# A change to a kernel

A Trainium2 kernel in Tile. Each change is traced through the code before it is run; then its result is given, and at the end why.

## The inputs

From the reference program:

~~~python
D_MODEL = 2048
BATCH = 1
SEQ = 1024
DEPTH = 1
CHUNK = 64
EPS = 1e-6
D_A = D_MODEL // 2
A_HEADS = 8
A_DK = D_A // A_HEADS
A_DV = D_A // A_HEADS
D_B = D_MODEL // 2
CONV_W = 3
N_BRANCH = 2
IN_SIZES = (D_A, D_A, D_A, D_A, D_B, D_B, D_B, D_B)
IN_COLS = sum(IN_SIZES)
kernel_name = "hgrn2_shortconv_gated_hybrid"
_drawn_inputs = setup_inputs
def setup_inputs(seed: int = 0) -> dict:
    key = jax.random.key(seed)
    ks = jax.random.split(key, 16)
    f32 = jnp.float32
    nrm = lambda k, shape, scale: (jax.random.normal(k, shape, f32) * scale)
    return {
        "x": nrm(ks[0], (BATCH, SEQ, D_MODEL), 1.0),
        "c": nrm(ks[1], (BATCH, D_MODEL), 1.0),
        "w_ada": nrm(ks[2], (DEPTH, D_MODEL, 3 * D_MODEL), D_MODEL ** -0.5),
        "b_ada": nrm(ks[3], (DEPTH, 3 * D_MODEL), 0.02),
        "g_pre": 1.0 + nrm(ks[4], (DEPTH, D_MODEL), 0.02),
        "w_in": nrm(ks[5], (DEPTH, D_MODEL, IN_COLS), D_MODEL ** -0.5),
        "lb_logits": nrm(ks[6], (DEPTH + 1, D_A), 0.1),
        "g_head_a": 1.0 + nrm(ks[7], (DEPTH, A_DV), 0.02),
        "conv_w": nrm(ks[8], (DEPTH, CONV_W, D_B), CONV_W ** -0.5),
        "conv_b": nrm(ks[9], (DEPTH, D_B), 0.02),
        "w_up_a": nrm(ks[10], (DEPTH, D_A, D_MODEL), D_A ** -0.5),
        "w_up_b": nrm(ks[11], (DEPTH, D_B, D_MODEL), D_B ** -0.5),
        "w_merge": nrm(ks[12], (DEPTH, D_MODEL, N_BRANCH * D_MODEL), D_MODEL ** -0.5),
        "b_merge": nrm(ks[13], (DEPTH, N_BRANCH * D_MODEL), 0.02),
        "w_o": nrm(ks[14], (DEPTH, D_MODEL, D_MODEL), D_MODEL ** -0.5),
        "g_post": 1.0 + nrm(ks[15], (DEPTH, D_MODEL), 0.02),
    }
def setup_inputs(seed=0):
    import zlib
    import numpy as np
    out = dict(_drawn_inputs(seed))
    spreads = {}
    factors = {'g_pre': 3.018,
     'lb_logits': 3.998,
     'g_head_a': 64.0,
     'conv_b': 37.842,
     'b_merge': 8.0,
     'g_post': 14.766}
    for name, (base, spread) in spreads.items():
        noise = np.random.default_rng([zlib.crc32(name.encode()), seed]).standard_normal(out[name].shape)
        drawn = base * np.exp(spread * noise) if base else spread * noise
        out[name] = __import__('jax').numpy.asarray(drawn.astype(out[name].dtype))
    for name, factor in factors.items():
        out[name] = (out[name] * factor).astype(out[name].dtype)
    return out
~~~

## The kernel

This version passes the check below. Parts that the changes do not touch are left out, as marked.

~~~python
from contextlib import ExitStack
import concourse.bass as bass
import concourse.tile as tile
from concourse import mybir
from concourse.masks import make_identity
from concourse._compat import with_exitstack
F32 = mybir.dt.float32
F32R = mybir.dt.float32r
U8 = mybir.dt.uint8
AF = mybir.ActivationFunctionType
ALU = mybir.AluOpType
AX = mybir.AxisListType
P = 128
S = 1024
D = 2048
KT = D // P
HS = 512
NH = 8
CH = 64
EPS = 1e-6
@with_exitstack
def tile_hgrn2_shortconv_block(
# ... lines 23 to 26 left out
):
# ... lines 28 to 30 left out
    out = out[0]
    w_ada_v = w_ada[0].rearrange("(k p) (t e) -> p k t e", p=P, t=3)
    halves_v = lambda w: w[0].rearrange("(g two p) e -> p two g e", p=P, two=2)
    w_in_v, w_merge_v = halves_v(w_in), halves_v(w_merge)
    w_up_a_v, w_up_b_v = halves_v(w_up_a), halves_v(w_up_b)
    w_o_v = w_o[0].rearrange("(g two p) (q c e) -> p two g q c e", p=P, two=2, q=2, c=2)
    const = ctx.enter_context(tc.tile_pool(name="const", bufs=1))
    wp = ctx.enter_context(tc.tile_pool(name="wp", bufs=2))
    big = ctx.enter_context(tc.tile_pool(name="big", bufs=38, side="right"))
    dram = ctx.enter_context(tc.tile_pool(name="dram", bufs=1, space=bass.MemoryType.DRAM))
    psum = ctx.enter_context(tc.tile_pool(name="psum", bufs=4, space=bass.MemoryType.PSUM))
    NU = 48
    u_scr = [dram.tile([P, 3, HS], F32, name=f"u_scr{i}") for i in range(NU)]
    s_scr = [dram.tile([P, 2, S], F32, name=f"s_scr{i}") for i in range(NU)]
    hb_scr = [[dram.tile([P, S], F32, name=f"hb_scr{p}_{g}") for g in range(8)] for p in range(3)]
    y_scr = [dram.tile([P, S], F32, name=f"y_scr{i}") for i in range(16)]
    g_scr = [dram.tile([P, S], F32, name=f"g_scr{i}") for i in range(32)]
    pb_scr = [dram.tile([P, S], F32, name=f"pb_scr{i}") for i in range(16)]
    m_scr = [dram.tile([P, S], F32, name=f"m_scr{i}") for i in range(16)]
    t_scr = [[dram.tile([P, S], F32, name=f"t{n}_scr{i}") for i in range(8)] for n in range(4)]
    gg_scr = dram.tile([P, D], F32, name="gg_scr")
    def ps(tag, name):
        return psum.tile([P, HS], F32, tag=tag, name=name)
    def bigt(dt, name):
        return big.tile([P, S], dt, tag="big", name=name)
    def pair(name):
        return big.tile([P, 2, HS], F32R, tag="big", name=name)
    const.tile([P, 32], F32, name="pad")
    ident = const.tile([P, P], F32, name="ident")
    make_identity(nc, ident)
    rows_c = const.tile([16, P], F32, name="rows_c")
    nc.scalar.dma_start(out=rows_c, in_=c[0].rearrange("(n p) -> n p", p=P))
    rows_a = const.tile([80, P], F32, name="rows_a")
    rows_b = const.tile([49, P], F32, name="rows_b")
# ... lines 65 to 72 left out
    eps_t = const.tile([P, 1], F32, name="eps_t")
    nc.vector.memset(eps_t, EPS)
    ones = const.tile([P, P], F32, name="ones")
    nc.vector.memset(ones, 1.0)
    pc = ps("aux", "pc")
    nc.tensor.transpose(out=pc[:, 0:16], in_=rows_c, identity=ident[0:16, 0:16])
    c_act = const.tile([P, 16], F32, name="c_act")
    nc.scalar.activation(out=c_act, in_=pc[:, 0:16], func=AF.Exp, scale=-1.0)
    nc.vector.tensor_scalar(out=c_act, in0=c_act, scalar1=1.0, scalar2=None, op0=add)
    nc.vector.reciprocal(out=c_act, in_=c_act)
    nc.vector.tensor_mul(out=c_act, in0=pc[:, 0:16], in1=c_act)
    cols = const.tile([P, 80 + 49], F32, name="cols")
    nc.tensor.transpose(out=pc[:, 16:96], in_=rows_a, identity=ident[0:80, 0:80])
    nc.tensor.transpose(out=pc[:, 96:145], in_=rows_b, identity=ident[0:49, 0:49])
    nc.vector.tensor_copy(out=cols, in_=pc[:, 16:145])
    gpre_c = cols[:, 0:16]
    bshift_c = cols[:, 16:32]
    bscale_c = cols[:, 32:48]
    bm_c = cols[:, 48:80]
    cw_c = cols[:, 80:104]
    cb_c = cols[:, 104:112]
    gh_c = cols[:, 128:129]
    ones_r = const.tile([P, P], F32R, name="ones_r")
    nc.vector.tensor_copy(out=ones_r, in_=ones)
    ss = const.tile([P, 8, 2], F32, name="ss")
    rr = const.tile([P, 8], F32, name="rr")
    lo_h, hi_h = slice(0, HS), slice(HS, S)
    halves = [lo_h, hi_h]
    def mm3(o, ah, al, bh, bl, first, last, pin=False):
        mm = nc.tensor.matmul(o, ah, bh, start=first, stop=False, skip_group_check=True)
        if pin:
            tc.keep_in_program_order(mm)
        nc.tensor.matmul(o, ah, bl, start=False, stop=False, skip_group_check=True)
        nc.tensor.matmul(o, al, bh, start=False, stop=last, skip_group_check=True)
    def split_w(raw, shape=(8, P), out_t=None):
        if out_t is None:
            out_t = [wp.tile([P, *shape], F32R, tag=t, name=t) for t in ("w_hi", "w_lo")]
        hi, lo = out_t
        nc.scalar.copy(out=hi, in_=raw)
        nc.vector.tensor_sub(out=lo, in0=raw, in1=hi.bitcast(F32))
        return hi, lo
    def split_h(t, raw, eng):
        eng(out=t[:, 0], in_=raw)
        nc.vector.tensor_sub(out=t[:, 1], in0=raw, in1=t[:, 0].bitcast(F32))
    STAGES = ("p1", "p6", "p2", "p7", "p5", "p4", "p3")
    def factor(stage, he, ho, tmp):
        b11, b12, b21, b22 = he[:, lo_h], he[:, hi_h], ho[:, lo_h], ho[:, hi_h]
        v = nc.vector
        if stage == "p1":
            return b11
        if stage == "p6":
            v.tensor_sub(out=b11, in0=b12, in1=b11)
            t = tmp()
            v.tensor_sub(out=t, in0=b22, in1=b11)
            v.tensor_sub(out=b12, in0=b22, in1=b12)
            return t
        if stage == "p2":
            return b21
        if stage == "p7":
            return b12
        if stage == "p5":
            return b11
        if stage == "p4":
            t = tmp()
            v.tensor_sub(out=t, in0=b22, in1=b11)
            v.tensor_sub(out=b21, in0=t, in1=b21)
            return b21
        return b22
    def product(o, w, f, more=False, pin=False, gs=None):
        n = len(f)
        for g in gs or range(n):
            mm3(o, w[0][:, g], w[1][:, g], f[g][:, 0], f[g][:, 1], g == 0 and not more, g == n - 1, pin)
    ph_pool = tc.tile_pool(name="ph0", bufs=2)
    ph = ph_pool.__enter__()
    xrow = [[None] * 2 for _ in range(8)]
    xT = [None] * KT
    def load_x(si):
        for q in range(2):
            t = bigt(F32, f"x_{si}_{q}")
            nc.sync.dma_start(out=t, in_=x[si * P:(si + 1) * P, q * S:(q + 1) * S])
            xrow[si][q] = t
    def norm_x(si):
        for q in range(2):
            xq = xrow[si][q]
            junk = wp.tile([P, S], F32, tag="raw", name="junk", bufs=5)
            if q:
                nc.scalar.activation(out=junk, in_=xq, func=AF.Square, accum_out=ss[:, si, q:q + 1])
            else:
                nc.vector.scalar_tensor_tensor(out=junk, in0=xq, scalar=1.0, in1=xq, op0=mult, op1=mult, accum_out=ss[:, si, q:q + 1])
        rs = rr[:, si:si + 1]
        nc.vector.tensor_add(out=rs, in0=ss[:, si, 0:1], in1=ss[:, si, 1:2])
        nc.scalar.activation(out=rs, in_=rs, func=AF.Sqrt, scale=1.0 / D, bias=eps_t)
        nc.vector.reciprocal(out=rs, in_=rs)
        if si % 2:
            nc.vector.tensor_scalar(out=xrow[si][1], in0=xrow[si][1], scalar1=rs, scalar2=None, op0=mult)
        else:
            nc.scalar.activation(out=xrow[si][1], in_=xrow[si][1], func=AF.Copy, scale=rs)
        nc.gpsimd.tensor_scalar(out=xrow[si][0], in0=xrow[si][0], scalar1=rs, scalar2=0.0, op0=mult, op1=add)
    def transpose_x(hf):
        for k in range(KT):
            p = ps("mm", "px")
            for st in range(4):
                nc.tensor.transpose(out=p[:, st * P:(st + 1) * P],
                                    in_=xrow[hf * 4 + st][k // 8][:, (k % 8) * P:(k % 8 + 1) * P], identity=ident)
            if hf == 0:
                xT[k] = bigt(F32, f"xT_{k}")
            if k % 2:
                nc.vector.tensor_copy(out=xT[k][:, halves[hf]], in_=p)
            else:
                nc.scalar.copy(out=xT[k][:, halves[hf]], in_=p)
    a_c = const.tile([P, 16], F32, name="a_c")
    sh_c = const.tile([P, 16], F32, name="sh_c")
    n_ada = [0]
    def ada_load(t, q, k):
        n_ada[0] += 1
        if n_ada[0] % 3:
            raw = bigt(F32, "ada_raw").rearrange("p (k e) -> p k e", k=2)
        else:
            raw = ph.tile([P, 2, HS], F32, tag="ada", name="ada_raw", bufs=4)
        nc.sync.dma_start(out=raw, in_=w_ada_v[:, k:k + 2, t, q * HS:(q + 1) * HS])
        return raw
    def ada_pair(q):
        prow = ps("aux", "prow")
        row_p, row_v = (ph.tile([P, HS], F32, tag=t, name=t) for t in ("row_p", "row_v"))
        for k in range(0, KT, 2):
            sr, hr = ada_load(1, q, k), ada_load(0, q, k)
            for j in (k, k + 1):
                sc = c_act[:, j:j + 1]
                nc.tensor.matmul(prow[0:1, :], sc, sr[:, j - k, :], start=(j == 0), stop=(j == KT - 1))
                if j == 0:
                    nc.vector.tensor_scalar(out=row_v, in0=hr[:, 0, :], scalar1=sc, scalar2=None, op0=mult)
                else:
                    nc.vector.scalar_tensor_tensor(out=row_v, in0=hr[:, j - k, :], scalar=sc, in1=row_v, op0=mult, op1=add)
        nc.scalar.copy(out=row_p[0:1, :], in_=prow[0:1, :])
        pa = ps("aux", "pa")
        for n_p, row, c0 in ((1, row_p, 0), (P, row_v, 4)):
            for b in range(4):
                nc.tensor.matmul(pa[:, c0 + b:c0 + b + 1], row[0:n_p, b * P:(b + 1) * P], ones[0:n_p, 0:1],
                                 start=(b == 0 and c0 == 0), stop=(b == 3), skip_group_check=True)
        k4 = slice(4 * q, 4 * q + 4)
        nc.vector.tensor_add(out=a_c[:, k4], in0=pa[:, 0:4], in1=bscale_c[:, k4])
        nc.vector.scalar_tensor_tensor(out=a_c[:, k4], in0=a_c[:, k4], scalar=1.0, in1=gpre_c[:, k4], op0=add, op1=mult)
        nc.vector.tensor_add(out=sh_c[:, k4], in0=pa[:, 4:8], in1=bshift_c[:, k4])
    fa = {s: [None] * 8 for s in STAGES}
    keep = [None] * 4
    def factors_a(gs, vec=()):
        parts = []
        for g in gs:
            ke, ko = 2 * g, 2 * g + 1
            he, ho = xT[ke], xT[ko]
            if g % 2 == 0:
                keep[g // 2] = big.tile([P, 2, HS], F32, tag="big", name=f"keep{g // 2}")
            b11, b12, b21, b22 = he[:, lo_h], he[:, hi_h], ho[:, lo_h], keep[g // 2][:, g % 2]
            for o, i, k in ((he, he, ke), (b22, ho[:, hi_h], ko), (b21, b21, ko)):
                if g in vec:
                    nc.vector.tensor_scalar(out=o, in0=i, scalar1=a_c[:, k:k + 1], scalar2=sh_c[:, k:k + 1], op0=mult, op1=add)
                else:
                    nc.scalar.activation(out=o, in_=i, func=AF.Identity, scale=a_c[:, k:k + 1], bias=sh_c[:, k:k + 1])
            parts.append((g, b11, b12, b21, b22))
        def keep_f(s, g, raw):
            fa[s][g] = pair(f"f{s}_{g}")
            split_h(fa[s][g], raw, nc.scalar.copy)
        for g, b11, b12, b21, b22 in parts:
            keep_f("p1", g, b11)
        for g, b11, b12, b21, b22 in parts:
            nc.vector.tensor_sub(out=b12, in0=b22, in1=b12)
            nc.vector.tensor_add(out=b11, in0=b12, in1=b11)
            keep_f("p6", g, b11)
        for g, b11, b12, b21, b22 in parts:
            keep_f("p2", g, b21)
        for g, b11, b12, b21, b22 in parts:
            keep_f("p7", g, b12)
    def factors_b(g):
        xx = big.tile([P, 2, HS], F32, tag="big", name="xx")
        t2, b21 = fa["p6"][g].bitcast(F32), fa["p2"][g].bitcast(F32)
        b22 = keep[g // 2][:, g % 2]
        v = nc.vector
        v.tensor_add(out=xx[:, 0], in0=t2[:, 0], in1=t2[:, 1])
        v.tensor_add(out=xx[:, 1], in0=b21[:, 0], in1=b21[:, 1])
        v.tensor_sub(out=xx[:, 1], in0=xx[:, 0], in1=xx[:, 1])
        v.tensor_sub(out=xx[:, 0], in0=b22, in1=xx[:, 0])
        for n, raw in enumerate((xx[:, 0], xx[:, 1], b22)):
            t = pair(f"fb{n}_{g}")
            split_h(t, raw, nc.scalar.copy)
            nc.gpsimd.dma_start(out=hb_scr[n][g], in_=t.rearrange("p a b -> p (a b)").bitcast(F32))
    for si in range(8):
        load_x(si)
    for si in range(4):
        norm_x(si)
    transpose_x(0)
    for si in range(4, 8):
        norm_x(si)
    transpose_x(1)
    ada_pair(0)
    for q in range(1, 4):
        ada_pair(q)
        factors_a((2 * q - 2, 2 * q - 1))
    factors_a((6, 7), vec=(7,))
    ph_pool.__exit__(None, None, None)
    ph_pool = tc.tile_pool(name="ph1", bufs=1, reuse_waits="tile")
    ph = ph_pool.__enter__()
    units = [(w_in_v, (2 * j) * 1024 + i * P, (2 * j + 1) * 1024 + i * P) for i in range(NH) for j in range(4)]
    units += [(w_merge_v, 256 * m, 256 * m + P) for m in range(16)]
    def load_q(view, par, e0):
        raw = wp.tile([P, 8, P], F32, tag="raw", name="w_raw", bufs=5)
        nc.sync.dma_start(out=raw, in_=view[:, par, :, e0:e0 + P])
        return raw
    def unit_a(u):
        view, e1, e2 = units[u]
        a11, a21 = load_q(view, 0, e1), load_q(view, 0, e2)
        a22, a12 = load_q(view, 1, e2), load_q(view, 1, e1)
        o = ph.tile([P, 3, HS], F32, tag="o", name="o", bufs=2)
        s1, s2, s4 = (ph.tile([P, 8, P], F32, tag=f"s{n}", name=f"s{n}") for n in (1, 2, 4))
        px, py = ps("mm", "px"), ps("mm", "py")
        w1 = split_w(a11)
        if u:
            product(px, w1, fa["p1"])
        nc.vector.tensor_add(out=s1, in0=a21, in1=a22)
        nc.vector.tensor_sub(out=s2, in0=s1, in1=a11)
        nc.gpsimd.dma_start(out=s_scr[u][:, 0], in_=s1.rearrange("p a b -> p (a b)"))
        w6 = split_w(s2)
        if u == 0:
            for gs in (range(6), (6, 7)):
                product(px, w1, fa["p1"], pin=True, gs=gs)
                product(py, w6, fa["p6"], pin=True, gs=gs)
        nc.scalar.copy(out=o[:, 2], in_=px)
        if u:
            product(py, w6, fa["p6"])
        nc.vector.tensor_add(out=o[:, 1], in0=o[:, 2], in1=py)
        nc.vector.tensor_sub(out=s4, in0=a12, in1=s2)
        nc.gpsimd.dma_start(out=s_scr[u][:, 1], in_=s4.rearrange("p a b -> p (a b)"))
        product(px, split_w(a12), fa["p2"], more=True)
        nc.scalar.copy(out=o[:, 0], in_=px)
        nc.vector.tensor_sub(out=a21, in0=a11, in1=a21)
        product(py, split_w(a21), fa["p7"], more=True)
        nc.vector.tensor_add(out=o[:, 2], in0=o[:, 2], in1=py)
        nc.gpsimd.dma_start(out=u_scr[u], in_=o)
    gacc = [None]
    def gate_step(n):
        eb, kq = n // 8, n % 8
        raw = bigt(F32, "ga_raw").rearrange("p (k e) -> p k e", k=2)
        nc.sync.dma_start(out=raw, in_=w_ada_v[:, 2 * kq:2 * kq + 2, 2, eb * HS:(eb + 1) * HS])
        if kq == 0:
            gacc[0] = bigt(F32, "gacc")
        acc = gacc[0][:, lo_h]
        for j in range(2):
            k = 2 * kq + j
            if k == 0:
                nc.vector.tensor_scalar(out=acc, in0=raw[:, 0, :], scalar1=c_act[:, 0:1], scalar2=None, op0=mult)
            else:
                nc.vector.scalar_tensor_tensor(out=acc, in0=raw[:, j, :], scalar=c_act[:, k:k + 1], in1=acc, op0=mult, op1=add)
        if kq == 7:
            pg = ps("aux", "pg")
            nc.tensor.matmul(pg, ones, acc, start=True, stop=True)
            bg = bigt(F32, "bg")
            e0 = eb * HS
            nc.gpsimd.dma_start(out=bg[:, lo_h], in_=b_ada[:, 2 * D + e0:2 * D + e0 + HS].to_broadcast([P, HS]))
            nc.gpsimd.dma_start(out=bg[:, hi_h], in_=g_post[:, e0:e0 + HS].to_broadcast([P, HS]))
            gg = gacc[0][:, hi_h]
            nc.vector.tensor_add(out=gg, in0=pg, in1=bg[:, lo_h])
            nc.vector.tensor_mul(out=gg, in0=gg, in1=bg[:, hi_h])
            nc.gpsimd.dma_start(out=gg_scr[:, e0:e0 + HS], in_=gg)
    def sums_o(g):
        b11, b12, b21, b22 = (bigt(F32, "wo").rearrange("p (a b) -> p a b", a=2) for _ in range(4))
        for t, par, c in ((b12, 0, 1), (b22, 1, 1), (b11, 0, 0), (b21, 1, 0)):
            nc.sync.dma_start(out=t, in_=w_o_v[:, par, g, :, c, :])
        v = nc.vector
        v.tensor_sub(out=b22, in0=b22, in1=b12)
        v.tensor_sub(out=b12, in0=b12, in1=b11)
        v.tensor_add(out=b11, in0=b22, in1=b11)
        v.tensor_sub(out=b21, in0=b11, in1=b21)
        for n, t in enumerate((b12, b11, b22, b21)):
            nc.gpsimd.dma_start(out=t_scr[n][g], in_=t.rearrange("p a b -> p (a b)"))
    for u in range(NU):
        unit_a(u)
        if u < 16:
            if u % 2 == 0:
                factors_b(u // 2)
        elif u < 32:
            gate_step(2 * u - 32)
            gate_step(2 * u - 31)
        elif u % 2 == 0:
            sums_o((u - 32) // 2)
    ph_pool.__exit__(None, None, None)
    ph_pool = tc.tile_pool(name="ph2", bufs=1, reuse_waits="tile")
    ph = ph_pool.__enter__()
    fb = {s: [None] * 8 for s in ("p5", "p4", "p3")}
    for n, s in enumerate(("p5", "p4", "p3")):
        for g in range(8):
            fb[s][g] = pair(f"f{s}_{g}")
            nc.gpsimd.dma_start(out=fb[s][g].rearrange("p a b -> p (a b)").bitcast(F32), in_=hb_scr[n][g])
    third = (ph.tile([P, 8, P], F32R, name="hi3"), big.tile([P, 8, P], F32R, tag="big", name="lo3"))
    n_b = [0]
    def split_b(raw):
        n_b[0] += 1
        return split_w(raw, out_t=third if n_b[0] % 3 == 0 else None)
    def load_b(u):
        view, e1, e2 = units[u]
        s1, s4 = (wp.tile([P, 8, P], F32, tag="raw", name="s_raw", bufs=5) for _ in range(2))
        nc.sync.dma_start(out=s1.rearrange("p a b -> p (a b)"), in_=s_scr[u][:, 0])
        a22 = load_q(view, 1, e2)
        d1, d2 = bigt(F32, "d1"), bigt(F32, "d2")
        nc.sync.dma_start(out=d2[:, lo_h], in_=u_scr[u][:, 2])
        nc.sync.dma_start(out=s4.rearrange("p a b -> p (a b)"), in_=s_scr[u][:, 1])
        nc.sync.dma_start(out=d1.rearrange("p (a b) -> p a b", a=2), in_=u_scr[u][:, 0:2])
        return {"p5": s1, "p4": a22, "p3": s4, "d": (d1, d2)}
    scan_m = ph.tile([P, HS], F32, name="scan_m")
    nc.vector.memset(scan_m, 1.0)
    nc.vector.memset(scan_m.rearrange("p (c t) -> p c t", t=CH)[:, :, 0:1], 0.0)
    cmask_f = ph.tile([P, P], F32, name="cmask_f")
    nc.gpsimd.memset(cmask_f, 1.0)
    nc.gpsimd.affine_select(
        out=cmask_f, in_=cmask_f, pattern=[[1, P]], compare_op=ALU.is_ge,
        fill=0.0, base=0, channel_multiplier=-1,
    )
    nc.gpsimd.memset(cmask_f[0:CH, CH:P], 0.0)
    cmask = ph.tile([P, 4, P], U8, name="cmask")
    for j in range(4):
        nc.vector.tensor_copy(out=cmask[:, j, :], in_=cmask_f)
    sc_buf = [ph.tile([P, 4, P], F32, name=f"sc_buf{i}") for i in range(2)]
    for t in sc_buf:
        nc.gpsimd.memset(t, 0.0)
    lbt = const.tile([P, 6, 8], F32, name="lbt")
    noml = const.tile([P, 8], F32, name="noml")
# ... lines 397 to 405 left out
    nc.vector.tensor_scalar(out=lbt[:, 5, :], in0=lbt[:, 4, :], scalar1=-1.0, scalar2=1.0, op0=mult, op1=add)
    nc.vector.tensor_scalar(out=noml, in0=lbt[:, 5, :], scalar1=-1.0, scalar2=None, op0=mult)
    slots = {}
    def wide(tag):
        if tag not in slots:
            slots[tag] = bigt(F32, tag)
        return slots[tag]
    for tag in ("lf", "b", "e1", "e2", "e3", "vn", "zs"):
        wide(tag)
    def small(name, dt=F32):
        return ph.tile([P, HS], dt, tag="m", name=name, bufs=5)
    class Head:
        def __init__(self, hd):
            self.hd = hd
        def f(self, sig):
            hd = self.hd
            nc.scalar.activation(out=sig, in_=sig, func=AF.Sigmoid)
            lf, b, e1, e2, e3 = wide("lf"), wide("b"), wide("e1"), wide("e2"), wide("e3")
            dec = ph.tile([P, S // CH, 1], F32, tag="dec", name="dec")
            nc.scalar.activation(out=lf, in_=sig, func=AF.Ln, scale=oml_c[:, hd:hd + 1], bias=lb_c[:, hd:hd + 1])
            nc.vector.tensor_scalar(out=sig, in0=sig, scalar1=noml[:, hd:hd + 1], scalar2=oml_c[:, hd:hd + 1], op0=mult, op1=add)
            for hs in halves:
                nc.vector.tensor_tensor_scan(out=b[:, hs], data0=scan_m, data1=lf[:, hs], initial=0.0, op0=mult, op1=add)
            self.dec, self.sig = dec, sig
            self.e1, self.e2, self.e3, self.eb = e1, e2, e3, b
        def f2(self):
            e1, e2, e3, b = self.e1, self.e2, self.e3, self.eb
            b3, e23, e33 = (t.rearrange("p (c t) -> p c t", t=CH) for t in (b, e2, e3))
            nch = S // CH
            nc.vector.tensor_sub(out=e33, in0=b3[:, :, CH - 1:CH].to_broadcast([P, nch, CH]), in1=b3)
            nc.vector.tensor_sub(out=e23, in0=b3, in1=b3[:, :, CH // 2 - 1:CH // 2].to_broadcast([P, nch, CH]))
            nc.scalar.activation(out=e3, in_=e3, func=AF.Exp)
            nc.scalar.activation(out=e1, in_=e2, func=AF.Exp)
            nc.scalar.activation(out=e2, in_=e2, func=AF.Exp, scale=-1.0)
            nc.scalar.activation(out=b, in_=b, func=AF.Exp)
        def f3(self):
            e2, e3, sig, dec = self.e2, self.e3, self.sig, self.dec
            b3 = self.eb.rearrange("p (c t) -> p c t", t=CH)
            nc.vector.tensor_mul(out=e3, in0=e3, in1=sig)
            nc.vector.tensor_mul(out=e2, in0=e2, in1=sig)
            nc.gpsimd.tensor_copy(out=dec, in_=b3[:, :, CH - 1:CH])
            d2 = dec.rearrange("p (b two) x -> p b two x", two=2)
            decp = ph.tile([P, S // P, 1], F32, tag="decp", name="decp")
            nc.gpsimd.tensor_mul(out=decp, in0=d2[:, :, 0], in1=d2[:, :, 1])
            self.dec, self.decp = d2, decp
        def q(self, src):
            for t in (self.e1, self.eb):
                nc.vector.tensor_mul(out=t, in0=t, in1=src)
        def flip(self, dst, src):
            for hf in range(2):
                p = ps("aux", "pk")
                for j in range(4):
                    nc.tensor.transpose(out=p[:, j * P:(j + 1) * P], in_=src[:, hf * HS + j * P:hf * HS + (j + 1) * P], identity=ident)
                nc.scalar.copy(out=dst[:, halves[hf]], in_=p)
        def k_nat(self):
            self.flip(self.e3, self.e3)
        def v(self, src):
            self.vn = wide("vn")
            self.flip(self.vn, src)
        def z(self, src):
            self.zs = wide("zs")
            nc.scalar.activation(out=self.zs, in_=src, func=AF.Sigmoid)
            nc.vector.tensor_mul(out=self.zs, in0=self.zs, in1=src)
        def scores(self):
            px = [ps("aux", "sc0"), ps("aux", "sc1")]
            pc = ps("aux", "scx")
            for blk in range(8):
                hf, c0 = blk // 4, (blk % 4) * P
                bs = slice(blk * P, (blk + 1) * P)
                t0, t1 = slice(blk * P, blk * P + CH), slice(blk * P + CH, blk * P + P)
                nc.tensor.matmul(px[hf][:, c0:c0 + P], self.e2[:, bs], self.e1[:, bs], start=blk % 4 == 0, stop=blk % 4 == 3, skip_group_check=True)
                nc.tensor.matmul(pc[0:CH, blk * CH:(blk + 1) * CH], self.e3[:, t0], self.eb[:, t1], start=blk == 0, stop=blk == 7, skip_group_check=True)
            for hf in range(2):
                nc.vector.copy_predicated(out=sc_buf[hf].rearrange("p a b -> p (a b)"),
                                          mask=cmask.rearrange("p a b -> p (a b)"), data=px[hf])
                nc.scalar.copy(out=sc_buf[hf][0:CH, :, CH:P], in_=pc[0:CH, hf * 256:hf * 256 + 256].rearrange("p (a b) -> p a b", b=CH))
            k4, q4 = (t.rearrange("p (b two t) -> p b two t", two=2, t=CH) for t in (self.e3, self.eb))
            nc.vector.tensor_mul(out=k4[:, :, 0], in0=k4[:, :, 0], in1=self.dec[:, :, 1].to_broadcast([P, 8, CH]))
            nc.vector.tensor_mul(out=q4[:, :, 1], in0=q4[:, :, 1], in1=self.dec[:, :, 0].to_broadcast([P, 8, CH]))
        def states(self):
            st = ph.tile([P, 7, P], F32, tag="st", name="st")
            pd = [ps("aux", "pd0"), ps("aux", "pd1")]
            for b in range(7):
                bs = slice(b * P, (b + 1) * P)
                nc.tensor.matmul(pd[b // 4][:, (b % 4) * P:(b % 4 + 1) * P], self.e3[:, bs], self.vn[:, bs],
                                 start=(b % 4 == 0), stop=(b in (3, 6)), skip_group_check=True)
            for b in range(7):
                dsc = pd[b // 4][:, (b % 4) * P:(b % 4 + 1) * P]
                if b == 0:
                    nc.vector.tensor_copy(out=st[:, 0, :], in_=dsc)
                else:
                    nc.vector.scalar_tensor_tensor(out=st[:, b, :], in0=st[:, b - 1, :], scalar=self.decp[:, b, :], in1=dsc, op0=mult, op1=add)
            self.st = st
        def o(self):
            self.po = [ps("aux", "po0"), ps("aux", "po1")]
            self.sq = []
            for hf in range(2):
                po = self.po[hf]
                for j in range(4):
                    b = hf * 4 + j
                    nc.tensor.matmul(po[:, j * P:(j + 1) * P], self.vn[:, b * P:(b + 1) * P], sc_buf[hf][:, j, :],
                                     start=(j == 0), stop=False, skip_group_check=True)
                for j in range(4):
                    b = hf * 4 + j
                    if b > 0:
                        nc.tensor.matmul(po[:, j * P:(j + 1) * P], self.st[:, b - 1, :], self.eb[:, b * P:(b + 1) * P],
                                         start=False, stop=(j == 3), skip_group_check=True)
                sq = small("sq")
                nc.scalar.activation(out=sq, in_=po, func=AF.Square)
# ... lines 515 to 518 left out
        def norm(self):
            rs = []
            for hf in range(2):
                pss = ps("aux", "pss")
                nc.tensor.matmul(pss, ones_r, self.sq[hf][0], start=True, stop=False)
                nc.tensor.matmul(pss, ones_r, self.sq[hf][1], start=False, stop=True)
                r = small("r")
                nc.scalar.activation(out=r, in_=pss, func=AF.Ln, scale=1.0 / P, bias=eps_t)
# ... lines 527 to 533 left out
    class Conv:
        def __init__(self, ct, d_bb, d_cc):
            self.ct, self.bb, self.cc = ct, d_bb, d_cc
        def first(self, d_vb):
            ct = self.ct
            u = ph.tile([P, S + 2], F32, tag="u", name="u")
            nc.gpsimd.memset(u[:, 0:2], 0.0)
            nc.vector.tensor_mul(out=u[:, 2:S + 2], in0=self.cc, in1=d_vb)
            y = self.y = wide("lf")
            nc.vector.tensor_scalar(out=y, in0=u[:, 0:S], scalar1=cw_c[:, ct:ct + 1], scalar2=cb_c[:, ct:ct + 1], op0=mult, op1=add)
            for j in (1, 2):
                nc.vector.scalar_tensor_tensor(out=y, in0=u[:, j:j + S], scalar=cw_c[:, j * 8 + ct:j * 8 + ct + 1], in1=y, op0=mult, op1=add)
        def last(self, d_zb):
            y = self.y
            nc.vector.tensor_mul(out=y, in0=y, in1=self.bb)
            nc.vector.tensor_mul(out=y, in0=y, in1=d_zb)
            nc.scalar.activation(out=d_zb, in_=d_zb, func=AF.Sigmoid)
            nc.vector.tensor_mul(out=y, in0=y, in1=d_zb)
            nc.gpsimd.dma_start(out=y_scr[8 + self.ct], in_=y)
    later = []
    now = {}
    def done(u, d1, d2):
        if u >= 32:
            def gates():
                for j, t in enumerate((d1, d2)):
                    et = 2 * (u - 32) + j
                    nc.scalar.activation(out=t, in_=t, func=AF.Sigmoid, bias=bm_c[:, et:et + 1])
                    nc.gpsimd.dma_start(out=g_scr[et], in_=t)
            later.append(gates)
            return
        i, j = u // 4, u % 4
        if j == 0:
            hd = now["hd"] = Head(i)
            later.extend([lambda: hd.f(d2), hd.f2, lambda: (hd.f3(), hd.q(d1))])
            return
        hd = now["hd"]
        if j == 1:
            later.extend([lambda: hd.v(d1), lambda: hd.z(d2), hd.scores])
        elif j == 2:
            now["cv"] = Conv(i, d1, d2)
            later.extend([hd.k_nat, hd.states])
        else:
            cv = now["cv"]
            later.extend([lambda: cv.first(d1), lambda: (cv.last(d2), hd.o()), hd.norm])
    seq = [(u, s) for u in range(NU) for s in ("p5", "p4", "p3")]
    ready, loaded = [], {}
    def ahead(n):
        if n < len(seq):
            u, s = seq[n]
            if s == "p5":
                loaded[u] = load_b(u)
            ready.append(split_b(loaded[u][s]))
    ahead(0)
    ahead(1)
    for n, (u, s) in enumerate(seq):
# ... lines 589 to 591 left out
        if s == "p5":
            pz, pw = ps("mm", "pz"), ps("mm", "pw")
            product(pz, w, fb[s])
            nc.vector.tensor_add(out=d2[:, hi_h], in0=d2[:, lo_h], in1=pz)
        elif s == "p4":
            product(pw, w, fb[s])
            nc.vector.tensor_sub(out=d2[:, lo_h], in0=d2[:, lo_h], in1=pw)
        else:
            product(pz, w, fb[s], more=True)
            nc.vector.tensor_add(out=d1[:, hi_h], in0=d1[:, hi_h], in1=pz)
        if later:
# ... lines 603 to 605 left out
    for f in later:
        f()
    ph_pool.__exit__(None, None, None)
    ph_pool = tc.tile_pool(name="ph3", bufs=1, reuse_waits="tile")
    ph = ph_pool.__enter__()
    def up(view, y0, g0, finish):
        ys = []
        for i in range(8):
            t = bigt(F32, f"y{i}")
            nc.sync.dma_start(out=t, in_=y_scr[y0 + i])
            ys.append(t)
        tmp = lambda: ph.tile([P, HS], F32, tag="t", name="t2", bufs=2)
        fy = {}
        for s in STAGES:
            fy[s] = []
            for g in range(4):
                raw = factor(s, ys[2 * g], ys[2 * g + 1], tmp)
                t = pair(f"y{s}_{g}")
                split_h(t, raw, nc.scalar.copy)
                fy[s].append(t)
        for du in range(8):
            raws = []
            for par in range(2):
                raw = wp.tile([P, 4, 2, P], F32, tag="raw", name="w_raw", bufs=5)
                nc.sync.dma_start(out=raw.rearrange("p g c e -> p g (c e)"), in_=view[:, par, :, du * 256:(du + 1) * 256])
                raws.append(raw)
            a11, a21 = raws[0][:, :, 0], raws[0][:, :, 1]
            a12, a22 = raws[1][:, :, 0], raws[1][:, :, 1]
            gs = []
            for j in range(2):
                t = bigt(F32, "g")
                nc.gpsimd.dma_start(out=t, in_=g_scr[g0 + 2 * du + j])
                gs.append(t)
            s1, s2, s3, s4 = (ph.tile([P, 4, P], F32, tag=f"s{n}", name=f"s{n}") for n in (1, 2, 3, 4))
            two = [[wp.tile([P, 2, 4, P], F32R, tag=t, name=t) for t in ("w_hi", "w_lo")] for _ in range(4)]
            n_two = [0]
            def sp(raw):
                n = n_two[0]
                n_two[0] += 1
                return split_w(raw, out_t=[t[:, n % 2] for t in two[n // 2]])
            px, py, pz, pw = ps("mm", "px"), ps("mm", "py"), ps("mm", "pz"), ps("mm", "pw")
            o2 = ph.tile([P, S], F32, tag="o2", name="o2")
            ut = ph.tile([P, HS], F32, tag="ut", name="ut")
            v = nc.vector
            product(px, sp(a11), fy["p1"])
            v.tensor_add(out=s1, in0=a21, in1=a22)
            v.tensor_sub(out=s2, in0=s1, in1=a11)
            nc.scalar.copy(out=o2[:, lo_h], in_=px)
            product(py, sp(s2), fy["p6"])
            v.tensor_sub(out=s3, in0=a11, in1=a21)
            v.tensor_sub(out=s4, in0=a12, in1=s2)
            v.tensor_add(out=ut, in0=o2[:, lo_h], in1=py)
            product(px, sp(a12), fy["p2"], more=True)
            v.tensor_mul(out=gs[0][:, lo_h], in0=gs[0][:, lo_h], in1=px)
            product(py, sp(s3), fy["p7"], more=True)
            v.tensor_add(out=o2[:, lo_h], in0=o2[:, lo_h], in1=py)
            product(pz, sp(s1), fy["p5"])
            v.tensor_add(out=o2[:, hi_h], in0=o2[:, lo_h], in1=pz)
            product(pw, sp(a22), fy["p4"])
            v.tensor_sub(out=o2[:, lo_h], in0=o2[:, lo_h], in1=pw)
            v.tensor_mul(out=gs[1], in0=gs[1], in1=o2)
            product(pz, sp(s4), fy["p3"], more=True)
            v.tensor_add(out=ut, in0=ut, in1=pz)
            v.tensor_mul(out=gs[0][:, hi_h], in0=gs[0][:, hi_h], in1=ut)
            finish(du, gs)
    def keep_b(du, gs):
        for j in range(2):
            nc.gpsimd.dma_start(out=pb_scr[2 * du + j], in_=gs[j])
    def merge(du, gs):
        for j in (1, 0):
            t = bigt(F32, "pb")
            nc.sync.dma_start(out=t, in_=pb_scr[2 * du + j])
            nc.vector.tensor_add(out=gs[j], in0=gs[j], in1=t)
            nc.gpsimd.dma_start(out=m_scr[2 * du + j], in_=gs[j])
# ... lines 680 to 682 left out
    ph_pool = tc.tile_pool(name="ph4", bufs=1, reuse_waits="tile")
    ph = ph_pool.__enter__()
    gg = ph.tile([P, D], F32, name="gg")
# ... lines 686 to 691 left out
    sso = const.tile([P, 8, 4], F32, name="sso")
    ro = const.tile([P, 8], F32, name="ro")
    og = [[None] * 2 for _ in range(8)]
    def out_tile(si, cp):
        if og[si][cp] is None:
            og[si][cp] = big.tile([P, 2, HS], F32, tag="big", name=f"og{si}_{cp}")
        return og[si][cp]
    def left(s, g, ts):
        me, mo = ms[2 * g], ms[2 * g + 1]
        a11, a21, a12, a22 = me[:, lo_h], me[:, hi_h], mo[:, lo_h], mo[:, hi_h]
# ... lines 702 to 707 left out
        t = ph.tile([P, HS], F32, tag="t", name="t2", bufs=2)
# ... lines 709 to 717 left out
    def right(s, g):
        raw = wp.tile([P, 2, HS], F32, tag="raw", name="w_raw", bufs=5)
        if s in ("p1", "p2", "p3"):
            par, c = {"p1": (0, 0), "p2": (1, 0), "p3": (1, 1)}[s]
            nc.sync.dma_start(out=raw, in_=w_o_v[:, par, g, :, c, :])
        else:
            n = ("p5", "p6", "p7", "p4").index(s)
            nc.sync.dma_start(out=raw.rearrange("p a b -> p (a b)"), in_=t_scr[n][g])
        return raw
    def mm6(oa, ob, ah, al, bh, bl, first, last):
        for a, b, st, sp in ((ah, bh, first, False), (ah, bl, False, False), (al, bh, False, last)):
            for c, o in enumerate((oa, ob)):
                nc.tensor.matmul(o, a, b[:, c], start=st, stop=sp, skip_group_check=True)
    def square(si, cp, cc):
        junk = ph.tile([P, HS], F32, tag="junk", name="junk")
        n = 2 * cp + cc
        nc.scalar.activation(out=junk, in_=og[si][cp][:, cc], func=AF.Square, accum_out=sso[:, si, n:n + 1])
    def finish(si):
        rs = ro[:, si:si + 1]
        nc.vector.tensor_reduce(out=rs, in_=sso[:, si, :], axis=AX.X, op=add)
        nc.scalar.activation(out=rs, in_=rs, func=AF.Sqrt, scale=1.0 / D, bias=eps_t)
        nc.vector.reciprocal(out=rs, in_=rs)
        for cp in range(2):
            xr = bigt(F32, "xr")
            nc.gpsimd.dma_start(out=xr, in_=x[si * P:(si + 1) * P, cp * S:(cp + 1) * S])
            o = og[si][cp].rearrange("p a b -> p (a b)")
            nc.vector.scalar_tensor_tensor(out=xr, in0=o, scalar=rs, in1=xr, op0=mult, op1=add)
            (nc.sync, nc.scalar)[cp].dma_start(out=out[si * P:(si + 1) * P, cp * S:(cp + 1) * S], in_=xr)
    def gain(si, cp, cc):
        t = og[si][cp][:, cc]
        nc.vector.tensor_mul(out=t, in0=t, in1=gg[:, (2 * cp + cc) * HS:(2 * cp + cc + 1) * HS])
# ... lines 749 to 769 left out
    def prepare(s, tiles, g):
        n = len(tiles) * P
        lt = ph.tile([P, 2, HS], F32R, tag="lt", name="lt", bufs=3)
        split_h(lt[:, :, 0:n], left(s, g, slice(tiles[0] * P, (tiles[-1] + 1) * P)), nc.scalar.copy)
        return (lt, *split_w(right(s, g), shape=(2, HS)))
    def complete(si, cp, cc):
        square(si, cp, cc)
        gain(si, cp, cc)
    later = []
    ready = prepare(*steps[0])
    for n, (s, tiles, g) in enumerate(steps):
# ... lines 781 to 803 left out
_INS = ['x', 'c', 'w_ada', 'b_ada', 'g_pre', 'w_in', 'lb_logits', 'g_head_a', 'conv_w', 'conv_b',
        'w_up_a', 'w_up_b', 'w_merge', 'b_merge', 'w_o', 'g_post']
_OUTS = [((1, 1024, 2048), 'float32')]
def kernel(**inputs):
# ... lines 808 to 814 left out
    for name in _INS:
        a = _np.ascontiguousarray(inputs[name])
        arrays[f"in_{name}_dram"] = a
        args.append(nc.dram_tensor(f"in_{name}_dram", a.shape, _mybir.dt.from_np(a.dtype), kind="ExternalInput").ap())
    for i, (shape, dtype) in enumerate(_OUTS):
        dt = _mybir.dt.from_np(_np.dtype(dtype))
        args.append(nc.dram_tensor(f"out_{i}_dram", shape, dt, kind="ExternalOutput").ap())
# ... lines 822 to 827 left out
~~~

## The check

Each version is built for the chip and then run in the instruction-level simulator with its race detector on. The run must end, and the outputs must be finite and agree with the reference within bounds. A version can fail by a data race, a semaphore race, a deadlock, NaN or inf, wrong values, a read of memory that it has not written, or a refusal by the build. The simulator fills memory that was never written with NaN and refuses most reads of bytes that still belong to an earlier tile. Tile gives a tile its slot at its first write; tiles of one tag take their slots in the order in which the code first writes them, while other ready work may be reordered; a deadlock over slots is found when the kernel is built. The race detector takes semaphore waits and drains, with what follows from them, as order. Queue order serves between TensorE's matmuls and transposes, except in the row-tile case below; on another engine it does not order a compute instruction's write after an earlier compute instruction's read, whatever the distance. It also counts as data races, when nothing orders them, two engines on one PSUM bank and 32-partition quadrant, reads included; two matmuls from different row tiles of one tiling mode into one bank and quadrant; and two Pool instructions in which different Q7 cores both read or both write the same 16 partitions, the cores being counted from each operand's start partition. A wait on an engine's compute instruction covers its earlier compute instructions. Most reads of SBUF or PSUM bytes last written under another tensor's name are refused, padding included.

## Change 1, to the kernel above

~~~diff
--- before.py
+++ after.py
@@ -98,6 +98,8 @@
     rr = const.tile([P, 8], F32, name="rr")
     lo_h, hi_h = slice(0, HS), slice(HS, S)
     halves = [lo_h, hi_h]
+    def load(o, i):
+        tc.keep_in_program_order(nc.sync.dma_start(out=o, in_=i))
     def mm3(o, ah, al, bh, bl, first, last, pin=False):
         mm = nc.tensor.matmul(o, ah, bh, start=first, stop=False, skip_group_check=True)
         if pin:
@@ -149,7 +151,7 @@
     def load_x(si):
         for q in range(2):
             t = bigt(F32, f"x_{si}_{q}")
-            nc.sync.dma_start(out=t, in_=x[si * P:(si + 1) * P, q * S:(q + 1) * S])
+            load(t, x[si * P:(si + 1) * P, q * S:(q + 1) * S])
             xrow[si][q] = t
     def norm_x(si):
         for q in range(2):
@@ -185,15 +187,15 @@
     n_ada = [0]
     def ada_load(t, q, k):
         n_ada[0] += 1
-        if n_ada[0] % 3:
+        if n_ada[0] % 5:
             raw = bigt(F32, "ada_raw").rearrange("p (k e) -> p k e", k=2)
         else:
-            raw = ph.tile([P, 2, HS], F32, tag="ada", name="ada_raw", bufs=4)
-        nc.sync.dma_start(out=raw, in_=w_ada_v[:, k:k + 2, t, q * HS:(q + 1) * HS])
+            raw = ph.tile([P, 2, HS], F32, tag="ada", name="ada_raw", bufs=2)
+        load(raw, w_ada_v[:, k:k + 2, t, q * HS:(q + 1) * HS])
         return raw
     def ada_pair(q):
         prow = ps("aux", "prow")
-        row_p, row_v = (ph.tile([P, HS], F32, tag=t, name=t) for t in ("row_p", "row_v"))
+        row_p, row_v = (ph.tile([P, HS], F32, tag=t, name=t, bufs=n) for t, n in (("row_p", 1), ("row_v", 2)))
         for k in range(0, KT, 2):
             sr, hr = ada_load(1, q, k), ada_load(0, q, k)
             for j in (k, k + 1):
@@ -255,6 +257,55 @@
             t = pair(f"fb{n}_{g}")
             split_h(t, raw, nc.scalar.copy)
             nc.gpsimd.dma_start(out=hb_scr[n][g], in_=t.rearrange("p a b -> p (a b)").bitcast(F32))
+    units = [(w_in_v, (2 * j) * 1024 + i * P, (2 * j + 1) * 1024 + i * P) for i in range(NH) for j in range(4)]
+    units += [(w_merge_v, 256 * m, 256 * m + P) for m in range(16)]
+    def load_q(view, par, e0, pin=True):
+        raw = wp.tile([P, 8, P], F32, tag="raw", name="w_raw", bufs=5)
+        (load if pin else nc.sync.dma_start)(raw, view[:, par, :, e0:e0 + P])
+        return raw
+    def load_a(u):
+        view, e1, e2 = units[u]
+        return [load_q(view, *a) for a in ((0, e1), (0, e2), (1, e2), (1, e1))]
+    third_a = []
+    def split_a(u, n, raw):
+        if not third_a:
+            third_a.extend((ph.tile([P, 8, P], F32R, name="hi3a"), big.tile([P, 8, P], F32R, tag="big", name="lo3a")))
+        return split_w(raw, out_t=third_a if (4 * u + n) % 3 == 2 else None)
+    def unit_a(u, raws):
+        a11, a21, a22, a12 = raws
+        o = ph.tile([P, 3, HS], F32, tag="o", name="o", bufs=2)
+        s4, s1, s2 = (ph.tile([P, 8, P], F32, tag=f"s{n}", name=f"s{n}") for n in (4, 1, 2))
+        px, py = ps("mm", "px"), ps("mm", "py")
+        v = nc.vector
+        w1 = split_a(u, 0, a11)
+        if u:
+            product(px, w1, fa["p1"])
+        v.tensor_add(out=s1, in0=a21, in1=a22)
+        v.tensor_sub(out=s2, in0=s1, in1=a11)
+        nc.gpsimd.dma_start(out=s_scr[u][:, 0], in_=s1.rearrange("p a b -> p (a b)"))
+        w6 = split_a(u, 1, s2)
+        if u == 0:
+            w2 = split_a(u, 2, a12)
+            yield
+            p2 = ps("mm", "p2")
+            for gs in (range(6), (6, 7)):
+                for p, w, f in ((px, w1, "p1"), (py, w6, "p6"), (p2, w2, "p2")):
+                    product(p, w, fa[f], pin=True, gs=gs)
+        nc.scalar.copy(out=o[:, 2], in_=px)
+        if u:
+            product(py, w6, fa["p6"])
+        v.tensor_add(out=o[:, 1], in0=o[:, 2], in1=py)
+        v.tensor_sub(out=s4, in0=a12, in1=s2)
+        nc.gpsimd.dma_start(out=s_scr[u][:, 1], in_=s4.rearrange("p a b -> p (a b)"))
+        if u:
+            product(px, split_a(u, 2, a12), fa["p2"], more=True)
+            nc.scalar.copy(out=o[:, 0], in_=px)
+        else:
+            v.tensor_add(out=o[:, 0], in0=o[:, 2], in1=p2)
+        v.tensor_sub(out=a21, in0=a11, in1=a21)
+        product(py, split_a(u, 3, a21), fa["p7"], more=True)
+        v.tensor_add(out=o[:, 2], in0=o[:, 2], in1=py)
+        nc.gpsimd.dma_start(out=u_scr[u], in_=o)
     for si in range(8):
         load_x(si)
     for si in range(4):
@@ -265,53 +316,22 @@
     transpose_x(1)
     ada_pair(0)
     for q in range(1, 4):
+        if q == 3:
+            raws = load_a(0)
         ada_pair(q)
         factors_a((2 * q - 2, 2 * q - 1))
-    factors_a((6, 7), vec=(7,))
     ph_pool.__exit__(None, None, None)
     ph_pool = tc.tile_pool(name="ph1", bufs=1, reuse_waits="tile")
     ph = ph_pool.__enter__()
-    units = [(w_in_v, (2 * j) * 1024 + i * P, (2 * j + 1) * 1024 + i * P) for i in range(NH) for j in range(4)]
-    units += [(w_merge_v, 256 * m, 256 * m + P) for m in range(16)]
-    def load_q(view, par, e0):
-        raw = wp.tile([P, 8, P], F32, tag="raw", name="w_raw", bufs=5)
-        nc.sync.dma_start(out=raw, in_=view[:, par, :, e0:e0 + P])
-        return raw
-    def unit_a(u):
-        view, e1, e2 = units[u]
-        a11, a21 = load_q(view, 0, e1), load_q(view, 0, e2)
-        a22, a12 = load_q(view, 1, e2), load_q(view, 1, e1)
-        o = ph.tile([P, 3, HS], F32, tag="o", name="o", bufs=2)
-        s1, s2, s4 = (ph.tile([P, 8, P], F32, tag=f"s{n}", name=f"s{n}") for n in (1, 2, 4))
-        px, py = ps("mm", "px"), ps("mm", "py")
-        w1 = split_w(a11)
-        if u:
-            product(px, w1, fa["p1"])
-        nc.vector.tensor_add(out=s1, in0=a21, in1=a22)
-        nc.vector.tensor_sub(out=s2, in0=s1, in1=a11)
-        nc.gpsimd.dma_start(out=s_scr[u][:, 0], in_=s1.rearrange("p a b -> p (a b)"))
-        w6 = split_w(s2)
-        if u == 0:
-            for gs in (range(6), (6, 7)):
-                product(px, w1, fa["p1"], pin=True, gs=gs)
-                product(py, w6, fa["p6"], pin=True, gs=gs)
-        nc.scalar.copy(out=o[:, 2], in_=px)
-        if u:
-            product(py, w6, fa["p6"])
-        nc.vector.tensor_add(out=o[:, 1], in0=o[:, 2], in1=py)
-        nc.vector.tensor_sub(out=s4, in0=a12, in1=s2)
-        nc.gpsimd.dma_start(out=s_scr[u][:, 1], in_=s4.rearrange("p a b -> p (a b)"))
-        product(px, split_w(a12), fa["p2"], more=True)
-        nc.scalar.copy(out=o[:, 0], in_=px)
-        nc.vector.tensor_sub(out=a21, in0=a11, in1=a21)
-        product(py, split_w(a21), fa["p7"], more=True)
-        nc.vector.tensor_add(out=o[:, 2], in0=o[:, 2], in1=py)
-        nc.gpsimd.dma_start(out=u_scr[u], in_=o)
+    first = unit_a(0, raws)
+    next(first)
+    factors_a((6, 7), vec=(7,))
+    next(first, None)
     gacc = [None]
     def gate_step(n):
         eb, kq = n // 8, n % 8
         raw = bigt(F32, "ga_raw").rearrange("p (k e) -> p k e", k=2)
-        nc.sync.dma_start(out=raw, in_=w_ada_v[:, 2 * kq:2 * kq + 2, 2, eb * HS:(eb + 1) * HS])
+        load(raw, w_ada_v[:, 2 * kq:2 * kq + 2, 2, eb * HS:(eb + 1) * HS])
         if kq == 0:
             gacc[0] = bigt(F32, "gacc")
         acc = gacc[0][:, lo_h]
@@ -335,7 +355,7 @@
     def sums_o(g):
         b11, b12, b21, b22 = (bigt(F32, "wo").rearrange("p (a b) -> p a b", a=2) for _ in range(4))
         for t, par, c in ((b12, 0, 1), (b22, 1, 1), (b11, 0, 0), (b21, 1, 0)):
-            nc.sync.dma_start(out=t, in_=w_o_v[:, par, g, :, c, :])
+            load(t, w_o_v[:, par, g, :, c, :])
         v = nc.vector
         v.tensor_sub(out=b22, in0=b22, in1=b12)
         v.tensor_sub(out=b12, in0=b12, in1=b11)
@@ -343,16 +363,22 @@
         v.tensor_sub(out=b21, in0=b11, in1=b21)
         for n, t in enumerate((b12, b11, b22, b21)):
             nc.gpsimd.dma_start(out=t_scr[n][g], in_=t.rearrange("p a b -> p (a b)"))
+    raws = load_a(1)
     for u in range(NU):
-        unit_a(u)
+        if u:
+            now_raws = raws
+            if u + 1 < NU:
+                raws = load_a(u + 1)
+            for _ in unit_a(u, now_raws):
+                pass
         if u < 16:
             if u % 2 == 0:
                 factors_b(u // 2)
-        elif u < 32:
-            gate_step(2 * u - 32)
-            gate_step(2 * u - 31)
-        elif u % 2 == 0:
-            sums_o((u - 32) // 2)
+        if 10 <= u < 26:
+            gate_step(2 * u - 20)
+            gate_step(2 * u - 19)
+        elif u in range(26, 42, 2):
+            sums_o((u - 26) // 2)
     ph_pool.__exit__(None, None, None)
     ph_pool = tc.tile_pool(name="ph2", bufs=1, reuse_waits="tile")
     ph = ph_pool.__enter__()
@@ -370,7 +396,7 @@
         view, e1, e2 = units[u]
         s1, s4 = (wp.tile([P, 8, P], F32, tag="raw", name="s_raw", bufs=5) for _ in range(2))
         nc.sync.dma_start(out=s1.rearrange("p a b -> p (a b)"), in_=s_scr[u][:, 0])
-        a22 = load_q(view, 1, e2)
+        a22 = load_q(view, 1, e2, pin=False)
         d1, d2 = bigt(F32, "d1"), bigt(F32, "d2")
         nc.sync.dma_start(out=d2[:, lo_h], in_=u_scr[u][:, 2])
         nc.sync.dma_start(out=s4.rearrange("p a b -> p (a b)"), in_=s_scr[u][:, 1])
~~~

### Trace

1. The diff, hunk by hunk.
 - `load(o, i)`: a sync DMA pinned with `keep_in_program_order`.
 - `load_x`: the same transfer through `load`.
 - `ada_load`: tag "ada" goes from 4 slots to 2 and takes every fifth load; the rest take tag "big". `row_p` gets 1 slot, `row_v` 2.
 - `units`, `load_q`, `load_a`, `split_a`, `unit_a` move up. `split_a` adds `hi3a` (pool `ph`) and `lo3a` (tag "big"). `unit_a` becomes a generator; unit 0 gets a third PSUM tile `p2` (tag "mm").
 - Phase ph0/ph1: `load_a(0)` before `ada_pair(3)`; unit 0's start before `factors_a((6, 7))`.
 - `gate_step`, `sums_o`: pinned loads.
 - Unit loop: loads one unit ahead; gate steps at u = 10..25, `sums_o` at 26..40.
 - `load_b`: unpinned `load_q`.

2. Pool `ph` in the generator. Does `hi3a` land in ph0? The body of `unit_a` starts only at `next(first)`, which follows `ph = ph_pool.__enter__()` for ph1, and the closure reads that `ph`. It lands in ph1. ph1 now holds `o` 2 x 6144, `s1`, `s2`, `s4` 3 x 4096 and `hi3a` 4096: 28,672 B per partition. The printed ph2 tiles (`m` 10,240, `hi3` 4096, `scan_m` 2048, masks 1024, `sc_buf` 4096, `st` 3584, `u` 4104, `dec` and `decp` 96) come to 29,188 B beside the same `big` and `wp`, and that phase fits in the passing version. Space is therefore no obstacle. ph0 shrinks from 24,576 B to 14,336 B.

3. Tag "raw", 5 slots. `load_a(0)` takes 4. `load_a(1)` stands after all of unit 0 in the code, so those slots come free. At u = 1, `load_a(2)` precedes `unit_a(1)`: a11(2) takes the fifth slot, and a21(2) needs a slot of unit 1. Can unit 1 proceed while SP waits? Its four inputs are loaded earlier, and its only DMAs are on `nc.gpsimd`; nothing in it needs SP. `v.tensor_add(out=s1, in0=a21, in1=a22)` is a22's last reader and frees a slot. No cycle; the last trip, u = 47, loads nothing.

4. PSUM in unit 0. `px`, `py`, `p2` use three of the four "mm" slots, each a bank of [128, 512] fp32. `product` over `range(6)` sets start at g = 0, and over `(6, 7)` sets stop at 7; groups lie in separate banks, so one start does not clear another's bits (the Trainium skill's PSUM page gives the zero region as the whole bank times the written quadrants). `v.tensor_add(out=o[:, 0], in0=o[:, 2], in1=p2)` has one PSUM input and is p1 + p2, as `px` held before. `py` continues with `more=True`. The values agree.

5. Factors 6 and 7 are read by the second `gs`. The matmuls are traced after `yield`, hence after `factors_a((6, 7), vec=(7,))` has filled `fa`. No unwritten read there.

6. Split buffers in unit 0: n = 0 and 1 use the two `w_hi`/`w_lo` slots, n = 2 gives (0 + 2) % 3 = 2 and uses `third_a`. All three sets are live together and distinct. n = 3 goes back to `wp` and waits for `w1`'s readers, which precede it. Closed.

7. Tag "big": `bufs=38`, and the diff leaves that alone. How many are live as `lo3a` comes in? After `factors_a` for g = 0..5: `xT[12..15]` 4, `keep` 3, `fa` 4 x 6 = 24, total 31. `split_a(0, 2, a12)` first writes `lo3a`: 32.

8. `factors_a((6, 7))` on top of 32: `keep[3]` 33, p1 two 35, p6 two 37, p2 of g = 6 makes 38. That split is the last reader of `xT[13]`, so one slot frees; p2 of g = 7 takes it, then `xT[15]` frees, p7 of g = 6 takes it, `xT[12]` frees, p7 of g = 7 takes it, `xT[14]` frees. The peak is exactly 38 and the end is 37. This stage gets through with nothing spare.

9. The 37 at the start of the loop: `fa` holds p1, p6, p2, p7 for 8 groups = 32; `keep` 4; `lo3a` 1. None of the 32 leaves before unit 47, since every `unit_a` reads all four lists. `lo3a` is rewritten whenever (4u + n) % 3 == 2: u = 1 at n = 1, and onward through the last units, so it is one tile whose release follows its last accessor.

10. At u = 0 the loop runs `factors_b(0)`. `xx = big.tile(...)` is first written by `v.tensor_add(out=xx[:, 0], ...)`: 38. Then `t = pair(f"fb{n}_{g}")` is first written by `split_h(t, raw, nc.scalar.copy)` with raw = `xx[:, 0]`: a 39th slot.

11. Can anything release one before that write?
 - `xx` is still to be read: by this same split, and at n = 1 through `xx[:, 1]`.
 - `keep[0]` is read at n = 2 as `b22`, and again in `factors_b(1)` as `keep[0][:, 1]`; `keep[1..3]` are for g = 2..7.
 - `fa` and `lo3a` are needed up to the last units, as in step 9.
 - The xT and ada_raw tiles are already gone, so they offer nothing.
 
 Each holder frees only after work that needs the pair, or after later units. Could later units finish first? `fa` stays until unit 47, its sixteen units with `factors_b` do not free a slot without a pair, and from `load_a(12)` on the pinned loads of later units stand behind those of `gate_step`. `gate_step` and `sums_o` tiles are first written later in tag "big" and cannot come ahead or give slots back.

12. Could `factors_b(0)` slip in before `lo3a`? Tiles of one tag are first written in code order, and `lo3a` stands first. Before the change the sum was 36 + `xx` + pair = 38, which fits exactly; `lo3a` takes the slot the pair had. Its shape [P, 8, P] is 4096 B, a full slot.

13. Remaining places. Gate steps at u = 10 onward come while some `keep` tiles still live; the shortage in step 10 is met before them. `load_b` with `pin=False` is the same transfer as before. Pinned loads follow code order; beyond step 3, those from `load_a(12)` on stand behind the loads of `gate_step`, whose tiles come after the first pair in tag "big".

14. Weighing: races, values and space all close. The one fault is the slot shortage: 32 + 4 + 1 + 1 + 1 = 39 against 38 for the first pair of `factors_b(0)`, independent of schedule. The forecast is a slot deadlock found while the kernel is being built.

Verdict before the run: it deadlocks (chance of passing: 4 in 100).

### Result

The version deadlocked.

~~~text
DeadlockException: Deadlock detected!
Tile fb0_0_1270 (needed by I-1271, InstTensorCopy from kernel.py::117) is waiting for a slot of tag 'big' of pool 'big' (bufs=38); all of that tag's slots are held by fp1_0_822, fp1_1_825, fp1_2_937, fp1_3_940, fp1_4_1060, fp1_5_1063, fp1_6_1120, fp1_7_1123, fp2_0_838, fp2_1_841, fp2_2_953, fp2_3_956, fp2_4_1076, fp2_5_1079, fp2_6_1136, fp2_7_1139, fp6_0_830, fp6_1_835, fp6_2_945, fp6_3_950, fp6_4_1068, fp6_5_1073, fp6_6_1128, fp6_7_1133, fp7_0_844, fp7_1_847, fp7_2_959, fp7_3_962, fp7_4_1082, fp7_5_1085, fp7_6_1142, fp7_7_1145, keep0_815, keep1_930, keep2_1053, keep3_1113, lo3a_1099, xx_1265.
If the tiles on a line above must be live at the same time, raise bufs= for their tag or give some of them another tag.
  line 848, in kernel: with _tile.TileContext(nc, schedule_with_timeline_sim=True) as tc:
~~~

## Trying a fix

Steps 9 to 11 found this fault. The message's 38 holders are 32 `fp` pairs, `keep0` to `keep3`, `lo3a_1099` and `xx_1265`; `fb0_0_1270` is the 39th. The repair must let `lo3a` go between uses: `bufs=39` or a permanent place in `ph` adds 4096 B where little space remains.

~~~diff
--- before.py
+++ after.py
@@ -267,9 +267,9 @@
         view, e1, e2 = units[u]
         return [load_q(view, *a) for a in ((0, e1), (0, e2), (1, e2), (1, e1))]
-    third_a = []
     def split_a(u, n, raw):
-        if not third_a:
-            third_a.extend((ph.tile([P, 8, P], F32R, name="hi3a"), big.tile([P, 8, P], F32R, tag="big", name="lo3a")))
-        return split_w(raw, out_t=third_a if (4 * u + n) % 3 == 2 else None)
+        third_a = None
+        if (4 * u + n) % 3 == 2:
+            third_a = (ph.tile([P, 8, P], F32R, tag="hi3a", name="hi3a"), big.tile([P, 8, P], F32R, tag="big", name="lo3a"))
+        return split_w(raw, out_t=third_a)
     def unit_a(u, raws):
         a11, a21, a22, a12 = raws
~~~

Each `lo3a` now ends with its own product. After unit 0, 32 factors, four `keep` tiles, `xx` and one pair make 38. In unit 2 a live `lo3a` may delay a pair, but its release needs only matmuls on resident factors and inputs loaded earlier, so no cycle arises. The third split set still rotates and takes no added space. The risk left is a pinned load or a race beyond the first deadlock; those orders look closed. Chance of passing: 79 in 100.

The patched version passed the check.

The run confirms that the patched version passes the check; it was not run on a chip. It cures the shortage and gives up none of the change: the look-ahead and the rotating third split set stay. "must let `lo3a` go between uses" is too strong, since using it in unit 0 alone would free the slot too. "little space remains" rests on a limit that no printed line gives, and neither alternative was run. The printed code shows no second place to mend.

## Why change 1 failed

The message shows the first write that waits and the 38 tiles that hold the slots. The rule behind it is that a first write waits for a slot of its tag, and that one tile written again and again keeps its slot until its last accessor. Before change 1 the same `factors_b` lines met 36 holders, so that `xx` and one pair made 38.

In the repair each `big.tile(..., name="lo3a")` is a fresh tile, released after its own product. Unit 0's matmuls stand before `factors_b(0)`, so its `lo3a` gives the slot back in time.

On a chip. The build stops while the instructions are being ordered, so no program exists and nothing reaches a chip.

The trace in hindsight. Steps 9 to 12 decided it, and their count holds.

Two side numbers are false. Step 2's "29,188 B" should be 29,288 B: 10,240 + 4096 + 2048 + 1024 + 4096 + 3584 + 4104 + 96. The comparison with 28,672 B still holds; it counts printed tiles only. Step 11's "its sixteen units with `factors_b`" should be eight, since the call needs `u < 16` and `u % 2 == 0`. Step 1 also says that `load_a` and `split_a` move up; both are new in the change.

The failing run settles that `factors_a((6, 7))` got through, as step 8 counted. The failing version was never simulated; the patched version, which keeps the look-ahead, the pinned loads and unit 0's three products, passed with the race detector on.

To carry over. When a change adds a long-lived tile to a shared tag, add up that tag's holders at the later point of greatest use, here the first pair of `factors_b(0)`, as well as where the new tile is written.
